# A change to a kernel

A Trainium2 kernel in raw Bass. Each change is traced through the code before it is run; then its result is given, and at the end why.

## The inputs

From the reference program:

~~~python
D_MODEL = 2048
BATCH = 1
SEQ = 512
DEPTH = 2
CHUNK = 64
N_MEM = 256
N_EVEN = (DEPTH + 1) // 2
N_ODD = DEPTH // 2
EPS = 1e-6
A_HEADS = 8
A_HEAD_DIM = 128
A_WIDTH = A_HEADS * A_HEAD_DIM
A_CONV = 4
B_HEADS = 8
B_QK_DIM = 64
B_QK_WIDTH = B_HEADS * 2 * B_QK_DIM
B_V_DIM = 2 * B_QK_DIM
B_WIDTH = B_HEADS * B_V_DIM
Q_BLOCK = 128
ROPE_THETA = 10000.0
C_WIDTH = D_MODEL
C_CONV = 3
M_HEADS = 4
M_HEAD_DIM = 128
M_WIDTH = M_HEADS * M_HEAD_DIM
AB_SIZES = (3 * A_WIDTH, A_WIDTH, A_HEADS, A_HEADS, B_QK_WIDTH, B_QK_WIDTH, B_WIDTH, B_WIDTH)
AB_IN = 4 * A_WIDTH + 2 * A_HEADS + 2 * B_QK_WIDTH + 2 * B_WIDTH
AB_OUT = A_WIDTH + B_WIDTH
kernel_name = 'hybrid_gdn_diffattn_shortconv_trunk'
_drawn_inputs = setup_inputs
def setup_inputs(seed: int = 0) -> dict:
    key = jax.random.key(seed)
    ks = jax.random.split(key, 22)
    f32 = jnp.float32
    def normal(k, shape, scale):
        return jax.random.normal(k, shape, f32) * scale
    def gain(k, shape):
        return 1.0 + normal(k, shape, 0.05)
    dt = jnp.exp(jax.random.uniform(ks[10], (N_EVEN, A_HEADS), f32, math.log(1e-3), math.log(1e-1)))
    return {
        'x': normal(ks[0], (BATCH, SEQ, D_MODEL), 1.0),
        'mem': normal(ks[1], (BATCH, N_MEM, D_MODEL), 1.0),
        'norm_pre': gain(ks[2], (DEPTH, D_MODEL)),
        'norm_post': gain(ks[3], (DEPTH, D_MODEL)),
        'xattn_norm_pre': gain(ks[4], (DEPTH, D_MODEL)),
        'xattn_norm_post': gain(ks[5], (DEPTH, D_MODEL)),
        'mem_norm': gain(ks[6], (DEPTH, D_MODEL)),
        'ab_w_in': normal(ks[7], (N_EVEN, D_MODEL, AB_IN), D_MODEL ** -0.5),
        'a_conv': normal(ks[8], (N_EVEN, A_CONV, 3 * A_WIDTH), A_CONV ** -0.5),
        'a_A_log': jnp.log(jax.random.uniform(ks[9], (N_EVEN, A_HEADS), f32, 1.0, 16.0)),
        'a_dt_bias': jnp.log(jnp.expm1(dt)),
        'a_out_norm': gain(ks[11], (N_EVEN, A_HEAD_DIM)),
        'b_lambda': normal(ks[12], (N_EVEN, 4, B_QK_DIM), 0.1),
        'b_out_norm': gain(ks[13], (N_EVEN, B_V_DIM)),
        'ab_w_out': normal(ks[14], (N_EVEN, AB_OUT, D_MODEL), AB_OUT ** -0.5),
        'c_w_in': normal(ks[15], (N_ODD, D_MODEL, 4 * C_WIDTH), D_MODEL ** -0.5),
        'c_conv': normal(ks[16], (N_ODD, C_CONV, C_WIDTH), C_CONV ** -0.5),
        'c_w_out': normal(ks[17], (N_ODD, C_WIDTH, D_MODEL), C_WIDTH ** -0.5),
        'm_w_q': normal(ks[18], (DEPTH, D_MODEL, 2 * M_WIDTH), D_MODEL ** -0.5),
        'm_w_kv': normal(ks[19], (DEPTH, D_MODEL, 2 * M_WIDTH), D_MODEL ** -0.5),
        'm_w_o': normal(ks[20], (DEPTH, M_WIDTH, D_MODEL), M_WIDTH ** -0.5),
    }
def setup_inputs(seed=0):
    import zlib
    import numpy as np
    out = dict(_drawn_inputs(seed))
    spreads = {}
    factors = {}
    for name, (base, spread) in spreads.items():
        noise = np.random.default_rng([zlib.crc32(name.encode()), seed]).standard_normal(out[name].shape)
        drawn = base * np.exp(spread * noise) if base else spread * noise
        out[name] = jnp.asarray(drawn.astype(out[name].dtype))
    for name, factor in factors.items():
        out[name] = (out[name] * factor).astype(out[name].dtype)
    return out
~~~

## The kernel

This version passes the check below. Parts that the changes do not touch are left out, as marked.

~~~python
import concourse.bass as bass
import concourse.mybir as mybir
import math
from contextlib import ExitStack
import numpy as np
F32, F32R = mybir.dt.float32, mybir.dt.float32r
ALU, ACT, AX = mybir.AluOpType, mybir.ActivationFunctionType, mybir.AxisListType
P = 128
T, D, MEM = 512, 2048, 256
KT = D // P
TT = T // P
EPS = 1e-6
HEADS, HD = 8, 128
QK = 64
MH = 4
CH = 64
# ... lines 17 to 27 left out
C_Q0, P_Q0 = C_OUT0 + 32, P_OUT0 + 8
C_O0, P_O0 = C_Q0 + 16, P_Q0 + 4
C_FILL0 = C_O0 + 8
C_C, P_C = C_FILL0 + 1, P_O0 + 8
C_OUT1, P_OUT1 = C_C + 128, P_C + 32
C_FILL1 = C_OUT1 + 32
C_Q1, P_Q1 = C_FILL1 + 1, P_OUT1 + 8
# ... lines 35 to 44 left out
PARAM = {}
# ... lines 46 to 57 left out
    def did(self, name=None):
        self.n += 1
        if name is not None:
            self.book[name] = self.n
        self.book["/"] = max(self.book.get("/", 0), self.n)
        return self.sem, 1
    def __call__(self, name, i=0):
        return self.sem, i * self.book.get("/", 0) + self.book.get(name, 1)
    def last(self):
        return self.sem, self.i * self.book.get("/", 0) + self.n
D_HOPS = (["tr", "dk", "qb", "e1", "e2", "vb", "e5"] + [f"{x}{s}" for s in (4, 5) for x in ("p", "y")]
          + ["uw"] + [f"{x}{c}" for c in range(T // CH) for x in ("r", "s")] + ["ft"])
# ... lines 70 to 78 left out
    return [first + int(a * (last - first) / total) for a in at_]
def placed(names, first, places):
    at_ = [first]
    for n in names[:-1]:
# ... lines 83 to 89 stand in the diff
KV_SLOTS = weighted(B_HOPS, 18, 59, B_REPLY)
C_PLACES = {"s0": 5, "t": 0, "s": 2, "o": 2, "t3": 2}
C_SLOTS = placed(C_HOPS, 42, C_PLACES)
LAST_UNITS = ([(f, t) for f in (0, 1) for t in range(TT)] + [(f, t) for f in (2, 3) for t in (0, 1)]
# ... lines 94 to 100 stand in the diff
    if k in tiles_:
        split(c0 + tiles_.index(k) + 3)
def ab_done(pair):
    return C_AB + 4 * (pair - P_AB + 1)
# ... lines 105 to 111 left out
KV_CHUNKS, KEY_CHUNKS = (16, 14), (8, 6)
def kv_place(c):
    return (0, c) if c < KV_CHUNKS[0] else (1, c - KV_CHUNKS[0])
def kv_chunk(l, c):
    keys, per = KEY_CHUNKS[l], KEY_CHUNKS[l] // 2
    return (c // per, 4 * (c % per)) if c < keys else (2 + c % 2, 4 * ((c - keys) // 2))
def opening_done(j):
    return 7 + j if j < 2 else 4 * (j + 1)
def hops_at(names, slots, lo, hi):
    return [n for n, s in zip(names, slots) if lo <= s < hi]
def build(nc, books, dram):
    ctx = ExitStack()
    with ctx:
        sb = lambda name, width, dt=F32: ctx.enter_context(nc.sbuf_tensor(name, [P, width], dt))
        sem = lambda name: ctx.enter_context(nc.semaphore(name))
        steps = lambda name: Steps(sem(name), books.setdefault(name, {}))
        X = sb("residual", KT * T)
        H_hi, H_lo = sb("input_hi", KT * T, F32R), sb("input_lo", KT * T, F32R)
# ... lines 130 to 142 left out
        m23 = ctx.enter_context(nc.psum_tensor("m23", [P, 2, T], F32))
# ... lines 144 to 146 left out
        pcol = lambda name, k: par[:, bass.ds(PARAM[name][0] + k, 1)]
# ... lines 148 to 176 left out
        u_tok, o_tok, sq = n_t, v_in, prod
# ... lines 178 to 197 left out
        gain = lambda f: (mk, mv)[f // 2][:, f % 2 * T:(f % 2 + 1) * T]
# ... lines 199 to 205 left out
        bank = lambda pair, n, width=T: acc[2 * (pair % 2) + n][:, 0:width]
# ... lines 207 to 211 left out
        flat = lambda m: m[:, :, :].rearrange("p b n -> p (b n)")
        halves = lambda t: t.rearrange("p (t a n) -> p t a n", a=2, n=CH)
        wq_q = wq.rearrange("p (t n) -> p t n", n=4 * CH)[:, :, CH:3 * CH]
        wq_w = wq.rearrange("p (t a n) -> p t a n", a=4, n=CH)[:, :, 0:4:3, :]
        xt = lambda k: X[:, bass.ds(k * T, T)]
        yt = lambda k: Y[:, bass.ds(k * T, T)]
# ... lines 218 to 225 left out
        hi_ready, lo_ready, chunk_used = sem("hi_ready"), sem("lo_ready"), sem("chunk_used")
        acc_free = sem("acc_free")
# ... lines 228 to 231 left out
        EA, EV = steps("evac_act"), steps("evac_vec")
        GM, GA, GV, GG = steps("delta_mm"), steps("delta_act"), steps("delta_vec"), steps("delta_pool")
        BM, BA, BV, BG = steps("attn_mm"), steps("attn_act"), steps("attn_vec"), steps("attn_pool")
        MM, MA, MV, MG = steps("mem_mm"), steps("mem_act"), steps("mem_vec"), steps("mem_pool")
        OA, OG = steps("outproj_act"), steps("outproj_pool")
        ZA, ZV = steps("split_act"), steps("split_vec")
        NM, NA, NV, NG = steps("norm_mm"), steps("norm_act"), steps("norm_vec"), steps("norm_pool")
# ... lines 239 to 246 left out
        def _(sp):
# ... lines 248 to 293 left out
            def start_loads():
                def x_tiles(first, end):
                    for k in range(first, end):
                        sp.dma_start(xt(k), dram["x"][k]).then_inc(x_in[k], 16)
# ... lines 298 to 323 left out
            for n in range(8):
                load_pair(dram["ab_w_out"], 4 * n, C_OUT0 + 4 * n)
                if n == 0:
                    for k in range(KT):
                        sp.wait_ge(*ZV(f"lo{k}"))
                        sp.dma_start(xt(k), dram["x"][k]).then_inc(reloaded, 16)
            def cross_loads(l):
                for c in range(16):
                    j, kt0 = opening_chunk(c)
# ... lines 333 to 339 stand in the diff
            kv_load(1, 0, 12, C_FILL0)
            conv_sections = (0, 2, 1, 3)
            for c in range(16):
                j, kt0 = opening_chunk(c)
                load(dram["c_w_in"], 32 * conv_sections[j] + kt0 // 4, C_C + c)
            with sp.Fori(1, 8) as n:
                for j, sec in enumerate(conv_sections):
                    load_pair(dram["c_w_in"], 32 * sec + 4 * n, C_C + 4 * j, n)
# ... lines 348 to 364 left out
        def _(act):
            is_split = set()
            def split(g, n=0):
                if isinstance(n, int):
                    g, n = g + 16 * n, 0
                    if g >= CHUNKS or g in is_split:
                        return
                    is_split.add(g)
                c, s = g % RAW_SLOTS, g % SPLIT_SLOTS
                act.wait_ge(raw_in[c], 16 * (g // RAW_SLOTS + 1) + 16 * (16 // RAW_SLOTS) * n)
                if g >= SPLIT_SLOTS:
                    act.wait_ge(chunk_used, 16 * n + g - SPLIT_SLOTS + 1)
                act.activation(w_hi[:, s * CW:(s + 1) * CW], raw[:, c * CW:(c + 1) * CW], ACT.Copy)\
                    .then_inc(hi_ready, 1)
# ... lines 379 to 411 left out
            def delta(name, i):
                if name == "begin":
                    GA.round(i)
                    act.wait_ge(*EV("s11", i))
                    for a in range(2):
                        act.activation(halves(sq)[:, :, 1 - a, :], halves(qc)[:, :, a, :], ACT.Square)\
                            .then_inc(*GA.did("sq"))
                    act.wait_ge(decay_in, 16 * i + 16)
                    act.activation(wq_q, tiles(gam), ACT.Exp).then_inc(*GA.did("edec"))
                elif name == "tr":
                    act.wait_ge(*GM("tr", i))
                    act.wait_ge(decay_out, 16)
                    for h in range(2):
                        for t in range(TT):
                            n, o = h * TT + t, slice(h * T + t * P, h * T + (t + 1) * P)
                            act.activation(c_t[:, o], M[h][:, t * P:(t + 1) * P], ACT.Square,
                                           accum_out=stat[:, n:n + 1]).then_inc(*GA.did("k_sq"))
                    for h in range(2):
                        for t in range(TT):
                            c = bass.ds((2 * i + h) * TT + t, 1)
                            o = slice(h * T + t * P, h * T + (t + 1) * P)
                            act.activation(k_in[:, o], M[h][:, t * P:(t + 1) * P], ACT.Copy, scale=k_in_scale[:, c])\
                                .then_inc(*GA.did("k_in"))
                elif name == "vb":
                    act.wait_ge(*GM("vb", i))
                    act.wait_ge(*GV("v_scale", i))
                    for h in range(2):
                        for t in range(TT):
                            n, o = h * TT + t, slice(h * T + t * P, h * T + (t + 1) * P)
                            act.activation(v_in[:, o], M[2 + h][:, t * P:(t + 1) * P], ACT.Copy,
                                           scale=v_scale[:, n:n + 1]).then_inc(*GA.did("v_in"))
                elif name == "dk":
                    act.wait_ge(*GV("gam", i))
                    act.activation(gam, gam, ACT.Exp).then_inc(*GA.did("gam"))
                elif name[0] == "p":
                    act.wait_ge(*GM(name, i))
                    if name == "p4":
                        act.wait_ge(*GV("t16", i))
# ... lines 450 to 457 stand in the diff
                    qs = slice(q0, q0 + CH)
                    act.wait_ge(*GM(name, i))
                    act.activation(head2(o_tok[qs, :])[:, :, t * P:(t + 1) * P], head2(M[2 + c % 2][qs, 0:2 * HD]),
                                   ACT.Copy).then_inc(*GA.did(f"o{c}"))
                    if c % 2:
                        act.wait_ge(*GA.last())
                        for h in range(2):
                            n, o = h * TT + t, slice(h * T + t * P, h * T + (t + 1) * P)
                            act.activation(c_t[:, o], o_tok[:, o], ACT.Square, accum_out=stat[:, n:n + 1])\
                                .then_inc(*GA.did("o_sq"))
                elif name == "end":
                    act.wait_ge(*GV("end", i))
                    act.activation(coef, minus_half[:, 0:1], ACT.Copy).then_inc(*GA.did("end"))
            def attn(name, i):
                if name in ("begin", "begin_k"):
# ... lines 473 to 475 left out
                    else:
                        BA.round(i)
                        act.wait_ge(acc_free, 2 * (P_AB + 4 * (4 + i) + 3))
                    for a in range(4):
                        b = a ^ 1
                        act.activation(rot[32 * a:32 * a + 32, :], src[32 * b:32 * b + 32, :], ACT.Copy)\
                            .then_inc(*BA.did(tag))
                elif name == "vt":
                    act.wait_ge(*BM("vt", i))
                    act.activation(v_tok, flat(m01), ACT.Copy).then_inc(*BA.did("v"))
                elif name[0] == "a":
# ... lines 487 to 491 left out
                    if t < TT:
                        n = (t + 1) * P
                        act.wait_ge(*BV(f"nm{h}{t}", i))
                        for m in range(2):
                            act.activation(prob[:, m * T:m * T + n], M[m][:, 0:n], ACT.Exp, bias=nmx[:, m:m + 1],
                                           scale=QK ** -0.5, accum_out=ssum[:, m:m + 1])\
# ... lines 498 to 504 left out
            def tanh_z(it, like):
# ... lines 506 to 508 left out
                for n in range(2):
                    act.wait_ge(acc_free, 2 * (P_AB + 4 * it) + n + 1)
                    act.activation(tanh_t[:, n * T:(n + 1) * T], xt(z_head(it, like, n)), ACT.Tanh, scale=0.5)\
                        .then_inc(*TA.did(f"t{n}"))
            def tanh_conv(it, sec, n):
# ... lines 514 to 516 left out
                act.activation(tanh_t[:, n * T:(n + 1) * T], (qc, kc, vc)[sec][:, n * T:(n + 1) * T], ACT.Tanh,
                               scale=0.5).then_inc(*EA.did(f"t{sec}{n}"))
            def mem_squares(g):
# ... lines 520 to 522 left out
                act.activation(tanh_t, mem_in_sb[:, 4 * g * MEM:4 * (g + 1) * MEM], ACT.Square)\
                    .then_inc(*MA.did(f"sq{g}"))
            def mem_high(l, g):
                if g == 0 or (l, g) == (0, 4):
                    act.wait_ge(chunk_used, C_KV if l else C_KV - 2 if g else C_KV - 3)
                for k in (2 * g, 2 * g + 1):
                    act.activation(mem_h(H_hi, l, k), mem_k(k), ACT.Copy, scale=pcol("mem_norm", l * KT + k))\
                        .then_inc(*MA.did(f"hi{l}{k}"))
            def ab_round(it, like):
# ... lines 532 to 547 left out
                def convolved(c):
                    if 1 <= like <= 4 and c in (1, 2):
                        tanh_conv(it - 1, 2, c - 1)
                    if like < 4 and c in (9, 10):
                        tanh_conv(it, 0, c - 9)
# ... lines 553 to 559 stand in the diff
                        projected(c)
                        convolved(c)
                        continue
                    if c == (0 if like <= 4 else 2):
# ... lines 564 to 566 left out
                    for k in range(4):
# ... lines 568 to 571 left out
                        if behind and k == 0:
                            split(C_AB + 16 * like + c + AHEAD, it - like)
# ... lines 574 to 583 left out
                    if c == 15 and like == 4:
                        act.wait_ge(*GA.last())
# ... lines 586 to 591 left out
            def split_input(r, src, c0, first=0, end=KT):
# ... lines 593 to 596 left out
                for k in range(first, end):
# ... lines 598 to 602 left out
                    act.wait_ge(chunk_used, C_KV + KV_CHUNKS[0] if r == 0 and k < 8 else c0 if r == 0 else c0 - 3 + k // 4)
                    act.activation(H_hi[:, k * T:(k + 1) * T], src(k), ACT.Copy).then_inc(*ZA.did(f"hi{k}"))
            def take_values(l):
                pair = P_KV + 3 * l + 2
                act.wait_ge(chunk_used, done_at(pair))
                act.wait_ge(acc_free, 2 * pair)
                act.wait_ge(*MG("pow"))
                act.wait_ge(*MV(f"lo1{4 * l + 11}"))
                for m in range(2):
                    act.activation(mv[:, (l * 2 + m) * MH * HD:(l * 2 + m + 1) * MH * HD], bank(pair, m), ACT.Copy,
                                   scale=t2[:, m:m + 1]).then_inc(acc_free, 1)
            for c in range(sum(KV_CHUNKS)):
                l, cl = kv_place(c)
                split(C_KV + c + AHEAD)
                if cl >= KEY_CHUNKS[l] and c % 2 == 0:
                    split(C_KV + c + AHEAD + 1)
# ... lines 619 to 626 left out
                for name in hops_at(B_HOPS, KV_SLOTS, 2 * c, 2 * c + 2):
                    attn(name, 3)
                if c >= 22:
                    split_input(0, xt, C_OUT0, c - 22, c - 21)
# ... lines 631 to 638 stand in the diff
                        .then_inc(*OA.did(f"s{2 * n + j}"))
            def out_phase(r, c0, p0, per):
                OA.round(r)
                for n in range(8):
                    for c in range(per):
# ... lines 644 to 650 stand in the diff
                out_square(r, 7, p0 + 7)
                if r:
                    split(c0 + 8 * per + 3)
            def again_high(i):
                RA.round(i)
                act.wait_ge(mem_again, 16 * i + 16)
                act.wait_ge(chunk_used, (C_O0, C_OUT1 + 30)[i])
                for k in range(4):
                    act.activation(again_k(again_hi, k), again_k(again, k), ACT.Copy, scale=pcol("mem_norm", KT + 12 + k))\
                        .then_inc(*RA.did(f"hi{k}"))
            def norm(r):
                NA.round(r)
                gain = ("x_pre", "norm_pre", "x_pre")[r]
                layer = (0, 1, 1)[r]
                for k in range(KT):
# ... lines 666 to 675 stand in the diff
                def gate(n):
                    for h in (2 * n, 2 * n + 1):
                        act.wait_ge(acc_free, 2 * (P_Q[l] + 2 + n) + h % 2 + 1)
                        act.activation(zt(h), cz[:, h * T:(h + 1) * T], ACT.Tanh, scale=0.5).then_inc(*CA.did(f"zt{h}"))
                def outputs(n):
                    act.wait_ge(chunk_used, LAYERS_Q[l] + 13)
                    for h in (2 * n, 2 * n + 1):
                        act.wait_ge(*CV(f"y{h}", l))
                        act.activation(H_hi[:, h * T:(h + 1) * T], cq[:, h * T:(h + 1) * T], ACT.Copy)\
                            .then_inc(*CA.did(f"hi{h}"))
                for c in range(16):
                    split(LAYERS_Q[l] + c + AHEAD)
                    for name in hops_at(C_HOPS, C_SLOTS, 4 * c, 4 * c + 4):
                        h = int(name[1])
                        if name[0] == "s":
                            act.wait_ge(*CV(f"nm{h}", l))
                            for t in range(TT):
                                act.activation(cp[:, t * MEM:(t + 1) * MEM], flat(m01)[:, t * MEM:(t + 1) * MEM],
                                               ACT.Exp, bias=nmx[:, t:t + 1], scale=q_scale[:, t:t + 1],
                                               accum_out=ssum[:, t:t + 1]).then_inc(*CA.did(f"p{h}"))
                        elif name[0] == "t":
                            act.wait_ge(*CM(name, l))
                            act.activation(cpt, flat(m23), ACT.Copy).then_inc(*CA.did(f"t{h}"))
                        else:
                            act.wait_ge(*CM(name, l))
                            act.activation(cq[:, h * T:(h + 1) * T], M[2], ACT.Copy, scale=0.5)\
# ... lines 702 to 714 left out
            def conv_tanh(n):
                for j in range(2):
                    act.wait_ge(acc_free, 2 * (P_C + 3) + j + 1 + 8 * n)
# ... lines 718 to 756 left out
        def _(pe):
# ... lines 758 to 761 left out
            def chunk(g, pair, kt0, last_kt, width=T, hi=None, lo=None, ready=None, between=None, n=0):
# ... lines 763 to 765 left out
                hi = hi or (lambda k: H_hi[:, k * T:(k + 1) * T])
# ... lines 767 to 1010 left out
            for c in range(sum(KV_CHUNKS)):
# ... lines 1012 to 1024 left out
                chunk(C_KV + c, P_KV + 3 * l + j, kt0, KT - 1 if l == 0 else KT - 5, width=MEM, between=between,
                      ready=(lambda kt: MV(f"lo{l}{kt}")) if j == 0 else None,
                      hi=lambda k: mem_h(H_hi, l, k), lo=lambda k: mem_h(H_lo, l, k))
# ... lines 1028 to 1052 left out
            def two_chunks(g, pair, ready):
                for half in range(2):
                    for n in range(2):
                        s = (g + n) % SPLIT_SLOTS
                        if half == 0:
                            pe.wait_ge(lo_ready, g + n + 1)
                            pe.wait_ge(acc_free, 2 * (pair + n - 1))
# ... lines 1060 to 1067 left out
                        if half == 1:
                            last.then_inc(chunk_used, 1)
            def out_phase(r, c0, p0, per, ready):
# ... lines 1071 to 1073 left out
                for n in range(0 if per > 1 else 2, 8):
                    for c in range(per):
                        if n == 7 and c == per - 1:
                            last_chunk(c0 + per * n + c, p0 + n, 4 * c, 4 * per - 1, r)
                        else:
                            chunk(c0 + per * n + c, p0 + n, 4 * c, 4 * per - 1, ready=ready if n == 0 else None)
            def norm(r):
                pe.wait_ge(*OA("s14", r))
                ss_part(sqt[:, 0:T], False, False)
                pe.wait_ge(*OA("s15", r))
                ss_part(sqt[:, T:2 * T], False, True).then_inc(*NM.did("ss"))
# ... lines 1085 to 1087 left out
                rows(lambda t: M[1][:, t * P:(t + 1) * P], lambda t: powed[:, t:t + 1], TT).then_inc(*NM.did("rows"))
                if r:
                    keys_again(r - 1, 2)
            def keys_again(i, first):
# ... lines 1092 to 1098 left out
                        out = M[2 + j][:, 0:MEM]
                        pe.matmul(out, w_hi[:, o:o + P], again_k(again_hi, k), start=k == 0, stop=False)
                        pe.matmul(out, w_hi[:, o:o + P], again_k(again_lo, k), start=False, stop=False)
                        last = pe.matmul(out, w_lo[:, o:o + P], again_k(again_hi, k), start=False, stop=k == 3)
# ... lines 1103 to 1109 stand in the diff
                    for k in range(4):
                        kt = 4 * q + k
                        x = slice(kt * T, (kt + 1) * T)
                        at_ = lambda n, j: ((c0 + 2 * q + n) % SPLIT_SLOTS) * CW + k * 256 + j * P
                        pe.wait_ge(*high(kt))
                        if kt == KT - 1:
                            pe.wait_ge(*NV(f"lo{kt}", r))
                            for n, j in ((0, 0), (0, 1), (1, 0), (1, 1)):
                                o = at_(n, j)
                                pe.matmul(bank(p0 + n, j), w_hi[:, o:o + P], H_hi[:, x], start=False, stop=False)
                                pe.matmul(bank(p0 + n, j), w_lo[:, o:o + P], H_hi[:, x], start=False, stop=False)
                                last = pe.matmul(bank(p0 + n, j), w_hi[:, o:o + P], H_lo[:, x], start=False, stop=True)
                                if j == 1:
                                    last.then_inc(chunk_used, 1)
                            continue
                        for n, j in ((0, 0), (0, 1), (1, 0), (1, 1)):
                            o = at_(n, j)
                            pe.matmul(bank(p0 + n, j), w_hi[:, o:o + P], H_hi[:, x], start=kt == 0, stop=False)
                            pe.matmul(bank(p0 + n, j), w_lo[:, o:o + P], H_hi[:, x], start=False, stop=False)
                        pe.wait_ge(*NV(f"lo{kt}", r))
                        for n, j in ((0, 0), (0, 1), (1, 0), (1, 1)):
# ... lines 1131 to 1133 left out
                            if k == 3 and j == 1:
                                last.then_inc(chunk_used, 1)
            def next_rms(r, c, k):
                if (c, k) == (9, 3):
                    pe.wait_ge(*NV("sum", r))
                    for t in range(TT):
                        last = pe.matmul(M[0][:, t:t + 1], acc_sq[:, t * P:(t + 1) * P], ones, start=True, stop=True)
                    last.then_inc(*NM.did("ss2"))
                if (c, k) == (10, 1):
                    pe.wait_ge(*NG("pow2", r))
                    rows(lambda t: M[1][:, t * P:(t + 1) * P], lambda t: powed[:, t:t + 1], TT)\
                        .then_inc(*NM.did("rows2"))
            def cross(l, r):
                CM.round(l)
                def hop(name):
                    h = int(name[1])
                    if name[0] == "s":
                        pe.wait_ge(acc_free, 2 * (P_Q[l] + h // 2) + h % 2 + 1)
                        if h == 0:
                            pe.wait_ge(*NV("rs", r))
# ... lines 1154 to 1182 left out
            def last_projection():
                def part(u, first, end):
# ... lines 1185 to 1195 left out
                    for kt in range(first, end):
                        if u < 3:
                            pe.wait_ge(*CV(f"lo{kt}", 1))
                        hi, lo = (H[:, kt * T:(kt + 1) * T][:, at_] for H in (H_hi, H_lo))
# ... lines 1200 to 1238 left out
        def _(dve):
            TTO, STT, TS = dve.tensor_tensor, dve.scalar_tensor_tensor, dve.tensor_scalar
            is_split = set()
            def split(g, n=0):
                if isinstance(n, int):
                    g, n = g + 16 * n, 0
                    if g >= CHUNKS or g in is_split:
                        return
                    is_split.add(g)
                c, s = g % RAW_SLOTS, g % SPLIT_SLOTS
                dve.wait_ge(hi_ready, 16 * n + g + 1)
                TTO(w_lo[:, s * CW:(s + 1) * CW], raw[:, c * CW:(c + 1) * CW],
                    w_hi[:, s * CW:(s + 1) * CW].bitcast(F32), ALU.subtract).then_inc(lo_ready, 1)
# ... lines 1252 to 1320 left out
            def delta(name, i):
# ... lines 1322 to 1362 left out
                elif name == "dk":
# ... lines 1364 to 1367 left out
                    dve.wait_ge(*GM("dk", i))
                    TTO(n_t, flat(m23), gam, ALU.mult).then_inc(*GV.did("nt"))
                    TTO(wq_q, wq_q, tiles(qc), ALU.mult).then_inc(*GV.did("qd"))
                elif name == "qb":
                    dve.wait_ge(*GM("qb", i))
                    TTO(qk_t, flat(m01), gam, ALU.mult).then_inc(*GV.did("qk"))
# ... lines 1374 to 1388 left out
                elif name == "e5":
# ... lines 1390 to 1395 left out
                elif name[0] == "y":
                    dve.wait_ge(*GM(name, i))
                    dve.wait_ge(*GV.last())
                    for a in range(2):
                        corner = lambda t: (halves(t)[CH * a:CH * a + CH, :, a, :] if name == "y4" else
                                            halves(t)[CH * a:CH * a + 32, :, a, 32:CH])
                        TTO(corner(inv_t), corner(inv_t), corner(flat(m01)), ALU.subtract)\
                            .then_inc(*GV.did("y5" if name == "y5" else None))
                    if name == "y4":
                        dve.wait_ge(*GV.last())
                        dve.transpose(inv, inv_t).then_inc(*GV.did("y4"))
                elif name == "uw":
                    dve.memset(v_new[0][CH:P, :], 0.0).then_inc(*GV.did())
                    dve.memset(v_new[1][0:CH, :], 0.0).then_inc(*GV.did())
                    dve.memset(state, 0.0).then_inc(*GV.did("st0"))
                elif name[0] == "r":
                    c = int(name[1])
# ... lines 1413 to 1418 stand in the diff
                    c = int(name[1])
                    t, half_ = c // 2, c % 2
                    dve.wait_ge(*GM(f"k{c}", i))
                    for h in range(2):
# ... lines 1423 to 1425 left out
                elif name == "s7":
                    dve.wait_ge(*GA("o_sq", i))
# ... lines 1428 to 1431 left out
                elif name == "ft":
                    dve.wait_ge(*GM("ft", i))
                    y = halves(X[:, bass.ds(2 * i * T, 2 * T)])
                    for a in range(2):
                        STT(out=y[:, :, a, :], in0=halves(flat(m01))[:, :, 1 - a, :], scalar=a_gain, in1=y[:, :, a, :],
                            op0=ALU.mult, op1=ALU.mult).then_inc(*GV.did("end"))
            def attn(name, i):
# ... lines 1439 to 1451 left out
                elif name[0] == "a" and name[2] != "4":
# ... lines 1453 to 1457 left out
                    TS(nmx[:, 0:2], mx[:, 0:2], -QK ** -0.5, None, ALU.mult).then_inc(*BV.did(f"nm{h}{t}"))
# ... lines 1459 to 1527 left out
            def mem_low(l, g):
                for k in (2 * g, 2 * g + 1):
                    dve.wait_ge(*MA(f"hi{l}{k}"))
                    STT(out=mem_h(H_lo, l, k), in0=mem_k(k), scalar=pcol("mem_norm", l * KT + k),
                        in1=mem_h(H_hi, l, k).bitcast(F32), op0=ALU.mult, op1=ALU.subtract).then_inc(*MV.did(f"lo{l}{k}"))
            def mem_rms(c):
                if c == 2:
                    dve.wait_ge(*MM("ss"))
                    TS(t1[:, 0:2], acc[2][:, 0:2], 1.0 / D, EPS, ALU.mult, ALU.add).then_inc(*MV.did("stat"))
# ... lines 1537 to 1540 left out
            def ab_round(it, like):
# ... lines 1542 to 1564 left out
                    if like and c < 3:
                        evacuate(it - 1, like - 1, 2, c, k)
                    for sec, at_ in ((0, 8), (1, 12)):
                        if at_ <= c < at_ + 3:
                            evacuate(it, like, sec, c - at_, k)
# ... lines 1570 to 1576 stand in the diff
                        projected(c)
                        for k in range(4):
                            evacuated(c, k)
                        continue
# ... lines 1581 to 1584 left out
                    for k in range(4):
# ... lines 1586 to 1589 left out
                        if behind and k == 0:
                            split(C_AB + 16 * like + c + AHEAD, it - like)
# ... lines 1592 to 1601 left out
            def take_keys(q):
# ... lines 1603 to 1605 left out
                dve.wait_ge(chunk_used, done_at(pair))
                dve.wait_ge(acc_free, 2 * pair)
                for n in range(2):
                    TTO(mkt(l, 2 * j + n), bank(pair, n, MEM), mem_root[:, :], ALU.mult).then_inc(acc_free, 1)
            def again_low(i):
                RV.round(i)
                for k in range(4):
                    dve.wait_ge(*RA(f"hi{k}", i))
                    STT(out=again_k(again_lo, k), in0=again_k(again, k), scalar=pcol("mem_norm", KT + 12 + k),
                        in1=again_k(again_hi, k).bitcast(F32), op0=ALU.mult, op1=ALU.subtract).then_inc(*RV.did(f"lo{k}"))
            def add_keys(i):
                dve.wait_ge(chunk_used, (C_FILL0, C_FILL1)[i] + 1)
# ... lines 1618 to 1624 left out
            def split_input(r, src, c0, first=0, end=KT):
# ... lines 1626 to 1629 left out
                for k in range(first, end):
                    dve.wait_ge(*ZA(f"hi{k}", r))
                    TTO(H_lo[:, k * T:(k + 1) * T], src(k), H_hi[:, k * T:(k + 1) * T].bitcast(F32), ALU.subtract)\
                        .then_inc(*ZV.did(f"lo{k}"))
            for c in range(sum(KV_CHUNKS)):
# ... lines 1635 to 1637 left out
                split(C_KV + c + AHEAD)
                if cl >= KEY_CHUNKS[l] and c % 2 == 0:
                    split(C_KV + c + AHEAD + 1)
# ... lines 1641 to 1650 left out
                    take_keys({4: 0, 8: 1, 19: 4, 22: 5}[c])
                for name in hops_at(B_HOPS, KV_SLOTS, 2 * c, 2 * c + 2):
                    attn(name, 3)
                if c >= 22:
                    split_input(0, xt, C_OUT0, c - 22, c - 21)
            def out_phase(r, c0, p0, per):
                def take(n):
                    if n < 7:
                        dve.wait_ge(chunk_used, done_at(p0 + n))
                    for j in range(2):
                        if n == 7:
                            dve.wait_ge(*(OA("s15", r) if j else NM("last0", r)))
                        dve.tensor_copy(yt(2 * n + j), bank(p0 + n, j)).then_inc(acc_free, 1)
                for n in range(8):
                    for c in range(per):
# ... lines 1666 to 1682 stand in the diff
                layer, next_layer = r // 2, (0, 1, 1, 1)[r]
                def scaled(k):
                    STT(out=yt(k), in0=yt(k), scalar=pcol(post, layer * KT + k), in1=M[1], op0=ALU.mult, op1=ALU.mult)\
                        .then_inc(*NV.did(f"y{k}"))
# ... lines 1687 to 1698 stand in the diff
                dve.wait_ge(acc_free, 2 * (P_OUT0 + 8, P_O0 + 8, P_OUT1 + 8, P_O1 + 8)[r])
# ... lines 1700 to 1707 stand in the diff
                    if k == 3 or k > 4:
                        low(k - 1 if k == 3 else k - 2)
                    split_ahead(split, VECTOR_AHEAD, k, (C_Q0, C_C, C_Q1)[r])
                dve.wait_ge(*NA("sq15", r))
            def sum_squares(r, c):
                for w in {7: (8,), 8: (4, 2, 1)}.get(c, ()):
                    if w < 8:
                        dve.wait_ge(*NV.last())
                    TTO(Y[:, 0:w * T] if w > 1 else acc_sq, Y[:, 0:w * T], Y[:, w * T:2 * w * T], ALU.add)\
                        .then_inc(*NV.did("sum"))
                if c == 9:
                    dve.wait_ge(*NM("ss2", r))
                    TS(stat[:, 0:4], M[0][:, 0:4], 1.0 / D, EPS, ALU.mult, ALU.add).then_inc(*NV.did("stat2"))
            def next_rows(r):
                dve.wait_ge(*NM("rows2", r))
                dve.tensor_copy(rs[:, :], M[1]).then_inc(*NV.did("rs"))
                dve.wait_ge(*NV.last())
            def cross(l, r):
# ... lines 1726 to 1729 left out
                def take(n):
                    dve.wait_ge(chunk_used, LAYERS_Q[l] + opening_done(n))
                    for j in range(2):
                        dst = (cq, cz)[n // 2][:, (2 * (n % 2) + j) * T:(2 * (n % 2) + j + 1) * T]
                        if n < 2:
                            dve.tensor_copy(dst, bank(P_Q[l] + n, j)).then_inc(acc_free, 1)
                        else:
                            TTO(dst, bank(P_Q[l] + n, j), rs[:, :], ALU.mult).then_inc(acc_free, 1)
# ... lines 1738 to 1743 left out
                def outputs(n):
# ... lines 1745 to 1750 left out
                    for h in (2 * n, 2 * n + 1):
                        o = slice(h * T, (h + 1) * T)
                        dve.wait_ge(*CA(f"hi{h}", l))
# ... lines 1754 to 1793 left out
            def last_projection():
# ... lines 1795 to 1806 left out
                def added(t):
                    dve.wait_ge(*FG(f"pow{t}"))
                    dve.wait_ge(*FV(f"g3{t}"))
                    for f in range(4 if t < TT - 1 else 3):
                        y4 = token_y(f, t).rearrange("p (k n) -> p k n", n=P)
# ... lines 1812 to 1814 left out
                behind = None
                for u, (f, t) in enumerate(LAST_UNITS):
# ... lines 1817 to 1822 left out
                    if behind is not None:
                        added(behind)
                        behind = None
                    if f == 3:
                        if t == 0:
                            dve.wait_ge(*FA("x15"))
                        behind = t
# ... lines 1830 to 1911 left out
        def _(pool):
# ... lines 1913 to 1983 left out
            y4 = token_y(3, 3).rearrange("p (k n) -> p k n", n=P)
            pool.tensor_tensor(y4, y4, token_x(3, 3), ALU.add).then_inc(*FG.did("z33"))
def done_at(pair):
    for p0, c0, n, per in ((P_O1, C_O1, 8, 1), (P_Q1, C_Q1, 4, 4), (P_OUT1, C_OUT1, 8, 4), (P_C, C_C, 32, 4),
                           (P_O0, C_O0, 8, 1), (P_OUT0, C_OUT0, 12, 4), (P_KV + 5, C_KV + 22, 1, 8), (P_KV + 3, C_KV + 16, 2, 3),
                           (P_KV + 2, C_KV + 8, 1, 8), (P_AB, C_AB, 34, 4)):
        if not isinstance(pair, int) or pair >= p0:
            return c0 + per * (pair - p0 + 1)
# ... lines 1992 to 2033 left out
    for final in (False, True):
# ... lines 2035 to 2043 left out
~~~

## The check

Each version is built for the chip and then run in the instruction-level simulator with its race detector on. The run must end, and the outputs must be finite and agree with the reference within bounds. A version can fail by a data race, a semaphore race, a deadlock, NaN or inf, wrong values, a read of memory that it has not written, or a refusal by the build. The simulator fills memory that was never written with NaN and refuses most reads of bytes that still belong to an earlier tile.

## Change 1, to the kernel above

~~~diff
--- before.py
+++ after.py
@@ -83,7 +83,7 @@
         at_.append(at_[-1] + places.get(n, places.get(n[0])))
     assert at_[-1] < 64, at_
     return at_
-D_PLACES = {"tr": 2, "dk": 7, "qb": 4, "e1": 0, "e2": 4, "vb": 8, "e5": 2, "p": 1, "y4": 3, "y5": 2, "uw": 1, "r0": 2,
+D_PLACES = {"tr": 2, "dk": 7, "qb": 4, "e1": 0, "e2": 4, "vb": 5, "e5": 5, "p": 1, "y4": 3, "y5": 2, "uw": 1, "r0": 2,
             "r": 1, "s0": 2, "s2": 2, "s4": 2, "s6": 2, "s": 1, "s7": 4}
 B_REPLY = {"vt": 1.2, "a": 0.8, "a00": 2.0, "a10": 2.0, "b": 1.2, "b03": 1.8, "b13": 1.8, "f": 0.6}
 D_SLOTS, B_SLOTS = placed(D_HOPS, 1, D_PLACES), weighted(B_HOPS, 18, 63, B_REPLY)
@@ -94,7 +94,7 @@
               + [(f, t) for t in (2, 3) for f in (2, 3)])
 MEM_TURNS = (2, 7, 8, 9, 10, 11, 12, 13)
 TURN_Q, TURN_K = 3, 7
-SPLIT_BEHIND = 13
+SPLIT_BEHIND = (9, 13)
 AHEAD = 2
 ACT_AHEAD, VECTOR_AHEAD = (1, 6, 7, 11, 12), (5, 8, 9, 13, 14)
 def split_ahead(split, tiles_, k, c0):
@@ -333,7 +333,7 @@
                     load(dram["m_w_q"], 16 * l + 4 * j + kt0 // 4, LAYERS_Q[l] + c)
                 for n in range(8):
                     load(dram["m_w_o"], 8 * l + n, LAYERS_O[l] + n)
-                    if (l, n) == (0, 4):
+                    if (l, n) == (0, 3):
                         sp.wait_ge(*CV("lo3", 0))
                         memory_again()
             cross_loads(0)
@@ -450,8 +450,8 @@
                     act.activation(prod, flat(m01), ACT.Copy).then_inc(*GA.did(name))
                 elif name == "uw":
                     act.wait_ge(*GM("uw", i))
+                    act.activation(wq_w, halves(flat(m23)), ACT.Copy).then_inc(*GA.did("w"))
                     act.activation(u_tok, flat(m01), ACT.Copy).then_inc(*GA.did("u"))
-                    act.activation(wq_w, halves(flat(m23)), ACT.Copy).then_inc(*GA.did("w"))
                 elif name[0] == "s":
                     c = int(name[1])
                     t, q0 = c // 2, CH * (1 - c % 2)
@@ -553,7 +553,7 @@
                     if like < 4 and c in (13, 14):
                         tanh_conv(it, 1, c - 13)
                 for c in range(16):
-                    behind = 1 <= like <= 4 and c == SPLIT_BEHIND
+                    behind = 1 <= like <= 4 and c in SPLIT_BEHIND
                     if not behind:
                         split(C_AB + 16 * like + c + AHEAD, it - like)
                     if like == 0:
@@ -631,8 +631,9 @@
             take_values(1)
             def out_square(r, n, pair):
                 for j in range(2):
-                    final = (n, j) == (7, 1)
-                    act.wait_ge(*((chunk_used, done_at(pair)) if final else (acc_free, 2 * pair + j + 1)))
+                    final = n >= 6
+                    act.wait_ge(*(NM("last0", r) if (n, j) == (7, 0) else (chunk_used, done_at(pair)) if final else
+                                  (acc_free, 2 * pair + j + 1)))
                     if n:
                         act.wait_ge(*OG(f"a{2 * n + j - 2}", r))
                     act.activation(sqt[:, j * T:(j + 1) * T], bank(pair, j) if final else yt(2 * n + j), ACT.Square)\
@@ -644,7 +645,7 @@
                         split(c0 + per * n + c + 1)
                         if c == 0 and n:
                             out_square(r, n - 1, p0 + n - 1)
-                        if r and (n, c) == (5 if per == 1 else 7, per - 1):
+                        if r and (n, c) == (4 if per == 1 else 7, per - 1):
                             again_high(r - 1)
                 for c in (1, 2):
                     split(c0 + 8 * per + c)
@@ -666,10 +667,10 @@
                     if r and k == 6:
                         act.wait_ge(chunk_used, (C_FILL0, C_FILL1)[r - 1] + 1)
                     act.wait_ge(*(NG(f"x{k}", r) if k > 1 else NV(f"x{k}", r)))
-                    if k > 1:
-                        act.activation(H_hi[:, k * T:(k + 1) * T], xt(k), ACT.Copy, scale=pcol(gain, layer * KT + k))\
-                            .then_inc(*NA.did(f"hi{k}"))
-                    act.activation(yt(k), xt(k), ACT.Square).then_inc(*NA.did(f"sq{k}"))
+                    act.activation(H_hi[:, k * T:(k + 1) * T], xt(k), ACT.Copy, scale=pcol(gain, layer * KT + k))\
+                        .then_inc(*NA.did(f"hi{k}"))
+                    for sq in ((), (0, 1))[k] if k < 2 else (k,):
+                        act.activation(yt(sq), xt(sq), ACT.Square).then_inc(*NA.did(f"sq{sq}"))
                     split_ahead(split, ACT_AHEAD, k, (C_Q0, C_C, C_Q1)[r])
             def cross(l):
                 CA.round(l)
@@ -1103,7 +1104,7 @@
                 if first == 2:
                     last.then_inc(chunk_used, 1)
             def opening(r, c0, p0):
-                high = lambda kt: NA(f"hi{kt}", r) if kt > 1 else NV(f"hi{kt}", r)
+                high = lambda kt: NA(f"hi{kt}", r)
                 pe.wait_ge(acc_free, 2 * p0)
                 for q in range(4):
                     pe.wait_ge(lo_ready, c0 + 2 * q + 2)
@@ -1413,6 +1414,8 @@
                     t, p0 = c // 2, CH * (c % 2)
                     ps = slice(p0, p0 + CH)
                     dve.wait_ge(*GM(name, i))
+                    if c == 0:
+                        dve.wait_ge(*GA("u", i))
                     TTO(head2(v_new[c % 2][ps, :]), head2(u_tok[ps, :])[:, :, t * P:(t + 1) * P],
                         head2(M[2 + c % 2][ps, 0:2 * HD]), ALU.subtract).then_inc(*GV.did(f"vn{c}"))
                 elif name[0] == "s" and name != "s7":
@@ -1570,7 +1573,7 @@
                 for c in range(16):
                     if (like, c) == (0, 8):
                         take_z(it, like)
-                    behind = 1 <= like <= 4 and c == SPLIT_BEHIND
+                    behind = 1 <= like <= 4 and c in SPLIT_BEHIND
                     if not behind:
                         split(C_AB + 16 * like + c + AHEAD, it - like)
                     if like == 0:
@@ -1666,17 +1669,18 @@
                         split(c0 + per * n + c + 1)
                         if c == 0 and n:
                             take(n - 1)
-                        if r and (n, c) == (5 if per == 1 else 7, per - 1):
+                        if r and (n, c) == (4 if per == 1 else 7, per - 1):
                             again_low(r - 1)
-                for c in (1, 2):
+                for c in (1, 2) if r == 2 else (1,):
                     split(c0 + 8 * per + c)
                 take(7)
             def norm(r):
                 NV.round(r)
                 dve.wait_ge(*NM("ss", r))
                 TS(stat[:, 0:4], M[0][:, 0:4], 1.0 / D, EPS, ALU.mult, ALU.add).then_inc(*NV.did("stat"))
-                if r:
-                    split((None, C_C, C_Q1)[r] + 2)
+                if r == 1:
+                    split(C_C + 1)
+                split((C_Q0, C_C, C_Q1)[r] + 2)
                 dve.wait_ge(*NM("rows", r))
                 post = ("norm_post", "x_post", "norm_post", "x_post")[r]
                 pre = ("x_pre", "norm_pre", "x_pre", None)[r]
@@ -1687,12 +1691,8 @@
                 def whole(k):
                     dve.wait_ge(*NV(f"y{k}", r))
                     TTO(xt(k), xt(k), yt(k), ALU.add).then_inc(*NV.did(f"x{k}"))
-                    dve.wait_ge(*NV.last())
-                    TS(H_hi[:, k * T:(k + 1) * T], xt(k), pcol(pre, next_layer * KT + k), None, ALU.mult)\
-                        .then_inc(*NV.did(f"hi{k}"))
-                    low(k)
                 def low(k):
-                    dve.wait_ge(*(NA(f"hi{k}", r) if k > 1 else NV.last()))
+                    dve.wait_ge(*NA(f"hi{k}", r))
                     STT(out=H_lo[:, k * T:(k + 1) * T], in0=xt(k), scalar=pcol(pre, next_layer * KT + k),
                         in1=H_hi[:, k * T:(k + 1) * T].bitcast(F32), op0=ALU.mult, op1=ALU.subtract)\
                         .then_inc(*NV.did(f"lo{k}"))
@@ -1700,8 +1700,10 @@
                 scaled(0)
                 whole(0)
                 scaled(1)
+                whole(1)
+                low(0)
                 scaled(2)
-                whole(1)
+                low(1)
                 for k in range(3, KT + 2):
                     if k < KT:
                         scaled(k)
~~~

### Trace

1. Hunks in order.
- a. D_PLACES: "vb" 8→5, "e5" 2→5; moves hop e5 three slots earlier.
- b. SPLIT_BEHIND becomes (9, 13); ACT and DVE tests become `c in`.
- c. SP: `memory_again()` follows load n=3 instead of n=4; semaphore mem_again, CV "lo3".
- d. ACT "uw": wq_w copy before u_tok copy; GA numbering; DVE "r0" gains a wait on GA "u".
- e. ACT out_square: `final = n >= 6`; new reads of bank(pair, 0/1) for n=6 and bank(pair, 0) for n=7, new waits.
- f. again_high and again_low move from n=5 to n=4 when per == 1.
- g. ACT norm: writes H_hi for k=0,1; squares of tiles 0,1 deferred to k=1; PE `high` and DVE `low` wait on NA "hi".
- h. DVE out_phase and norm: some splits move from the out_phase tail into norm.
- i. DVE norm order: whole(1), low(0), scaled(2), low(1).

2. Hunk a. `placed` adds the place of each name to reach the next. From 1: tr 1, dk 3, qb 10, e1 14, e2 14, vb 18. e5 was 26, now 23; p4 was 28, still 23+5=28. Later slots and the assert are unchanged. Hop order on every engine is unchanged; only the interleave with chunks shifts. The e5 bodies are left out.

3. Hunk b. For c=9 the split of chunk 16·like+11 moves to `behind and k == 0`, on both ACT and DVE, still ahead of the split at c=10. hi_ready and lo_ready keep counting in chunk order. PE needs it at chunk 11; the code between is left out, so a cycle cannot be traced.

4. Hunks c, f. again_high(0) waits `mem_again >= 16` and `chunk_used >= C_O0`. It now sits at n=4 of out_phase(1), after `split(C_O0+5)`. SP issues memory_again after load C_O0+3 and after CV "lo3", which cross(0) raises before out_phase(1). Can SP be stuck behind ACT? Load C_O0+3 needs only an earlier raw slot, freed by splits that precede n=4. again_low waits `RA(f"hi{k}", i)`, moved in step. No cycle.

5. Hunk d. GA "u" now has the higher count. DVE "r0" reads u_tok and waits `GA("u", i)` directly; r1 to r7 follow that wait on DVE. If PE's left-out r0 waits on GA "u" or "w", wq_w is complete either way, since "w" precedes "u". M[2] is overwritten by r0 after the "w" read of m23. Whether m01 is rewritten by PE before "u" completes depends on left-out lines; PE hop s0 plausibly depends on DVE vn0, which now follows "u".

6. Hunk e, n=6. The Trainium skill, "PSUM — Partial Sum Buffer", states that two engines on one bank and quadrant at once collide, a ScalarE read against a VectorE read included. The passing code respects this for the one PSUM square in `out_square`: take(7), j=1 waits `OA("s15", r)` before DVE copies bank(p0+7, 1), and PE's `ss_part` chain follows.
 After the change ACT runs out_square(r, 6, p0+6) at (n, c)=(7, 0): waits `chunk_used >= done_at(p0+6)` and OG a10/a11, then reads `bank(p0+6, j)` = acc[0], acc[1] for even p0+6, all 128 partitions.
 DVE runs take(6) at the same (7, 0): `dve.wait_ge(chunk_used, done_at(p0 + n))`, then `tensor_copy(yt(12+j), bank(p0+6, j))`. It has no wait on OA s12 or s13; the one OA wait there, on s15, exists only under `if n == 7`.
 Both engines are released by the same chunk_used value and read the same banks with nothing between them. OG a10 descends from s10, from take(5), so it orders nothing against take(6). The accesses are unordered, first at r=0.

7. Hunk e, (7, 0). ACT waits `NM("last0", r)` and reads bank(p0+7, 0). DVE take(7), j=0 waits the same `NM("last0", r)` and reads the same bank. A second unordered ACT/DVE pair on one bank. The NA/NM round state does not alter this: the lookup uses r explicitly.

8. Does PE overwrite those banks while ACT still reads them? Previously ACT read yt after acc_free, so acc_free meant the bank was free. Now take(6) raises acc_free without ACT having finished. The next writer of bank(p0+6, ·) is pair p0+8, in opening, which waits `acc_free >= 2*p0`. On PE, norm(r) precedes it (opening waits NA hi and NV lo of round r, which descend from NM "rows"), and norm waits `OA("s14", r)`, `OA("s15", r)`. Those counts exceed s12 and s13, so the write is ordered. bank(p0+7, 0) is likewise covered by s14. The write-after-read closes; the read-read conflict of steps 6 and 7 remains.

9. Does yt lose ordering? ACT no longer waits acc_free for take(6) and take(7) j=0. ACT's later write `yt(sq)` in norm follows NV x or NG x, which follow DVE `dve.wait_ge(acc_free, 2*(P_OUT0+8 ...))` and the scaled ops. Ordered.

10. Hunks g, i. ACT k=0: waits NV x0, writes H_hi tile 0, no square. k=1: waits NV x1, writes H_hi tile 1, squares into yt(0), yt(1). whole(0) and whole(1) read yt(0), yt(1) and complete at x0, x1, both waited. DVE: whole(1) waits y1 from scaled(1); low(0) waits NA hi0, which needs only x0; low(1) waits hi1. low reads xt(k), whose completion is implied through hi. H_hi readers of the out phase finish before NM "rows", which precedes x0. F32R output from ACT Copy with a scale pointer matches the k>1 form, a legal SBUF write. For r=1,2 the wait at k==6 is unchanged. No cycle: ACT split_ahead at k=1 splits c0+3 and waits chunk_used, unchanged.

11. Hunk h. r=0: tail splits C_Q0 only+1 offsets: c0+8·4=C_Q0, so C_Q0+1 in the tail, C_Q0+2 in norm; C_Q0 came in the loop. r=1: c0+8=C_FILL0, tail splits C_C, norm splits C_C+1, C_C+2. r=2: tail splits C_Q1, C_Q1+1, norm C_Q1+2. Order of lo_ready is kept and VECTOR_AHEAD continues at +3. ACT issues the matching hi splits before out_square(7), so hi_ready arrives. PE's ss and rows need none of these chunks.

12. Weighing. The moved splits, hops and norm order close on printed waits. The fault found is the unordered ACT and DVE reads of bank(p0+6, 0/1) and bank(p0+7, 0), present on every schedule from out_phase(0), where the passing version explicitly serialised the only such pair in `out_phase` through `OA("s15", r)`. Values would be unaffected in simulation unless the detector treats read-read bank access as a conflict; the check lists bank conflicts among races. Forecast: a PSUM bank conflict at take(6) against out_square(0, 6).

Verdict before the run: it fails with a data race (chance of passing: 17 in 100).

### Result

The version failed with a data race.

~~~text
PsumBankConflict: PSUM bank conflict (core 0): Activation READ(acc0) and the earlier DVE READ(acc0) both use PSUM bank 0, partitions 0-31, and nothing orders them: the earlier instruction is DVE instruction #1041 and engine Activation is only synchronized with DVE instructions through #1038.
Prior Instruction I-13766 : DVE TensorCopy wait:S[chunk_used]>=186 out=[dt.float32@work_set+6144:[[17024, 128], [1, 512]]] in=[dt.float32@acc0_set:[[512, 128], [1, 512]]]  update:S[acc_free]++1
Current Instruction I-2403 : ACT Activation wait:S[outproj_pool]>=12 out=[dt.float32@work_set+8704:[[17024, 128], [1, 512]]] in=[dt.float32@acc0_set:[[512, 128], [1, 512]], 0, 1, 0] func=ActivationFunctionType.Square  update:S[outproj_act]++1
~~~

## Trying a fix

Step 6 found this: `PsumBankConflict` names the DVE copy of `acc0` in `take(6)`, instruction #1041 released by `chunk_used>=186`, and the ACT Square, synchronised only through #1038. The repair must order both banks of `take(6)` and, by step 7, `bank(p0+7, 0)`.

~~~diff
--- before.py
+++ after.py
@@ -1662,6 +1662,6 @@
                         dve.wait_ge(chunk_used, done_at(p0 + n))
                     for j in range(2):
-                        if n == 7:
-                            dve.wait_ge(*(OA("s15", r) if j else NM("last0", r)))
+                        if n >= 6:
+                            dve.wait_ge(*OA(f"s{2 * n + j}", r))
                         dve.tensor_copy(yt(2 * n + j), bank(p0 + n, j)).then_inc(acc_free, 1)
                 for n in range(8):
~~~

Each DVE copy of n = 6 and 7 now follows the Square of the same bank, so no pair stays unordered and `acc_free` again covers both reads. `s14` descends from `last0`. ACT reaches s12 and s13 after the same splits as DVE, and their printed waits need none of the copies they now hold back, so no cycle shows. The left-out Pool waits and the hidden races of the other hunks, mainly the swapped `u` and `w`, remain the risk. Chance of passing: 80 in 100.

The patched version passed the check.

The pass confirms that ordering all four copies after their squares lets the whole changed kernel through; the patched version was not run on a chip. It is a cure: the squares still read PSUM directly and ahead of the copies. Three of the four copies are newly ordered; the copy of `bank(p0+7, 1)` already waited for s15. The `chunk_used` wait left for n=6 is redundant. The Pool waits and the swapped `u` and `w` were not tested alone.

## Why change 1 failed

The rule that decides the case is in the Trainium skill, "PSUM — Partial Sum Buffer": two engines may not access one bank and quadrant at once, even when both only read. In the passing kernel's `out_square` ACT squared only `bank(p0+7, 1)` from PSUM, and its copy waited for s15; for all the other squares there ACT read `yt` after `acc_free`, so the copy came first. With `final = n >= 6` ACT also reads `bank(p0+6, j)`, and no wait orders that read against the copy in `take(6)`.

A chip would be harmed when the reads overlap: the skill page reports status 1004 and mostly wrong read data.

The trace in hindsight. Step 6 decided it, with the right pair and rule.

Step 11 is false in "ACT issues the matching hi splits before out_square(7)": `split(c0 + 8 * per + 3)`, which is C_C+2 for r=1 and C_Q1+2 for r=2, follows `out_square(r, 7, p0 + 7)`.

Step 7's second pair, on bank(p0+7, 0), was never reached unordered in a run: the first run stopped before it, and the patched version waits for s14 there.

The message settles step 12's doubt: read against read on a bank counts. Step 12 is false in "the check lists bank conflicts among races": the check as printed names data and semaphore races and no bank conflict; it is the result that counts this one as a data race.

The pass of the patched version showed no fault in what steps 2 to 5 and 9 to 11 had cleared, though no hunk was run alone. It does not test step 8, because the patch makes `acc_free` follow the squares. Steps 2 to 5, and step 6's origin of OG a10, rested in part on left-out lines.

To carry over. When a change makes ScalarE read a PSUM bank directly instead of the SBUF copy, find VectorE's accesses to the same bank and quadrant, and check that each is ordered before or after ScalarE's read, by a wait on completion, direct or through other waits. A shared wait on the producer does not order the two readers.
